# A change to a kernel

A Trainium2 kernel in Tile. Each change is traced through the code before it is run; then its result is given, and at the end why.

## The inputs

From the reference program:

~~~python
D_MODEL = 1024
BATCH = 1
SEQ = 1024
DEPTH = 2
CHUNK = 64
SB_HEADS = 8
SB_HEAD_DIM = D_MODEL // 16
SB_WIDTH = SB_HEADS * SB_HEAD_DIM
SB_BLOCK = 128
HG_HEAD_DIM = D_MODEL // 8
HG_HEADS = 4
HG_WIDTH = HG_HEADS * HG_HEAD_DIM
HG_CHUNK = CHUNK // 4
MIX_WIDTH = SB_WIDTH + HG_WIDTH
IN_WIDTH = 3 * SB_WIDTH + 4 * HG_WIDTH
SPLIT_POINTS = (SB_WIDTH, 2 * SB_WIDTH, 3 * SB_WIDTH,
                3 * SB_WIDTH + HG_WIDTH, 3 * SB_WIDTH + 2 * HG_WIDTH,
                3 * SB_WIDTH + 3 * HG_WIDTH)
CONV_WIDTH = 31
D_FF = 4 * D_MODEL
N_AB = (DEPTH + 1) // 2
N_CONV = DEPTH // 2
RMS_EPS = 1e-6
LN_EPS = 1e-5
kernel_name = "hybrid_stickbreak_hgrn2_conformer_trunk"
_first_inputs = setup_inputs
_narrow_inputs = setup_inputs
~~~

The reference program's inputs, by name, type and shape:

~~~text
x: float32 [1, 1024, 1024]
norm_mix_g: float32 [2, 1024]
norm_ffn_g: float32 [2, 1024]
w_in_ab: float32 [1, 1024, 3584]
w_out_ab: float32 [1, 1024, 1024]
hg_lb_logits: float32 [3, 512]
hg_norm_g: float32 [1, 4, 128]
conv_w_glu: float32 [1, 1024, 2048]
conv_b_glu: float32 [1, 2048]
conv_w_dw: float32 [1, 31, 1024]
conv_b_dw: float32 [1, 1024]
conv_ln_g: float32 [1, 1024]
conv_ln_b: float32 [1, 1024]
conv_w_pw: float32 [1, 1024, 1024]
conv_b_pw: float32 [1, 1024]
w_ff1: float32 [2, 1024, 4096]
w_ff2: float32 [2, 4096, 1024]
final_norm_g: float32 [1024]
~~~

## The kernel

This version passes the check below.

~~~python
from contextlib import ExitStack
import concourse.bass as bass
import concourse.tile as tile
from concourse import mybir
from concourse.masks import make_identity
from concourse._compat import with_exitstack
F32 = mybir.dt.float32
F32R = mybir.dt.float32r
BF16 = mybir.dt.bfloat16
AF = mybir.ActivationFunctionType
ALU = mybir.AluOpType
PSUM = bass.MemoryType.PSUM
P = 128
D = 1024
T = 1024
H = 512
KT = D // P
FT = 32
NTAP = 31
HALO = NTAP - 1
TOKENS = (
    "v0a B S qk1a qk0a f0a q0a g0a i0a i0b v0b qk0b q0b qk1b g0b f0b qk2a qk2b v1a v1b qk3a f1a q1b "
    "q1a qk3b i1b f1b i1a g1b g1a qk4a qk4b v2a v2b f2a q2a qk5a qk5b i2a f3a q3a g2a i3a g3a qk7a "
    "f2b qk6a v3a L4 q2b L0 i2b L5 g2b L1 qk6b L2 X qk7b L6 v3b L7 p5 p2 p0 p3 p4 p1 p6 p7 L3 "
    "o5 o2 o0 o3 o4 o1 o6 o7 q3b N i3b "
    "f3b g3b m m m m m m m m m m m m m m m m ")
A_SPANS = [
    (4, 7, 9.5, 12.5), (3, 8, 13, 13.2), (17, 18, 18, 20), (18.5, 21, 24, 29.5), (31, 33, 33.5, 37),
    (35.5, 37.5, 37.5, 41.9), (46.5, 49, 55, 63), (48.5, 52, 67, 76)
]
G_SPANS = [
    (4.5, 8), (14, 19), (22, 28), (26, 32), (34.5, 40), (54, 60), (39, 43), (69, 79)
]
GF = 8
XW = 2
Z_PANELS = (2, 3)
PRIO, SPRIO = 400, 800
V_MIX, V_FFN, V_LB, V_HGN = 0, 16, 32, 44
V_BGLU, V_DW, V_BDW, V_LNG, V_LNB, V_BPW, V_FIN = 48, 64, 312, 320, 328, 336, 344
NV = 352
@with_exitstack
def kernel_body(
    ctx: ExitStack,
    tc: tile.TileContext,
    xT: bass.AP,
    vecs: bass.AP,
    w_in: bass.AP,
    w_out: bass.AP,
    w_glu: bass.AP,
    w_pw: bass.AP,
    w_ff1: bass.AP,
    w_ff2: bass.AP,
    out: bass.AP,
):
    nc = tc.nc
    PE, ACT, DVE, POOL = nc.tensor, nc.scalar, nc.vector, nc.gpsimd
    const = ctx.enter_context(tc.tile_pool(name="const", bufs=1))
    wp = ctx.enter_context(tc.tile_pool(name="wp", bufs=3))
    up = ctx.enter_context(tc.tile_pool(name="up", bufs=16))
    hx = ctx.enter_context(tc.tile_pool(name="hx", bufs=2 * KT))
    tp = ctx.enter_context(tc.tile_pool(name="tp", bufs=2))
    pm = ctx.enter_context(tc.tile_pool(name="pm", bufs=2, space=PSUM))
    vec = const.tile([P, NV], F32, name="vec")
    nc.scalar.dma_start(vec[:, :V_BGLU], vecs[:, :V_BGLU])
    ones = const.tile([P, 2], F32, name="ones")
    DVE.memset(ones, 1.0)
    nhalf = const.tile([P, 4], F32, name="nhalf")
    POOL.memset(nhalf, -0.5)
    one = tp.tile([P, H], F32, tag="sq", name="one")[:, :P]
    make_identity(nc, one)
    identr = const.tile([P, P], F32R, name="identr")
    ACT.activation(identr, one, AF.Copy)
    ident = identr.bitcast(F32)
    onesr = const.tile([P, P], F32R, name="onesr")
    DVE.memset(onesr.bitcast(F32), 1.0)
    const.tile([P, 96], F32, name="align")
    o_dram = [tc.dram_tile([P, T], F32, name=f"o_dram{i}") for i in range(KT)]
    def panel(src, n, hl=None):
        raw = wp.tile([P, KT * P], F32, tag="wraw", name="wraw", bufs=2)
        to = raw[:, :n]
        nc.sync.dma_start(to if len(src.shape) == 2 else to.rearrange("p (g c) -> p g c", g=src.shape[1]), src)
        if hl is None:
            t = wp.tile([P, 2, KT * P], F32R, tag="whl", name="whl")
            hl = t[:, 0], t[:, 1]
        hi, lo = hl
        with tc.high_priority(offset=PRIO):
            ACT.activation(hi[:, :n], raw[:, :n], AF.Copy)
            DVE.tensor_tensor(lo[:, :n], raw[:, :n], hi[:, :n].bitcast(F32), ALU.subtract)
        return hi, lo
    def gemm(ps, hl, mov, koff=0, start=True, stop=True):
        n = len(mov)
        whi, wlo = hl
        for k in range(n):
            c = slice((k + koff) * P, (k + koff + 1) * P)
            hi, lo = mov[k]
            PE.matmul(ps, whi[:, c], hi, start=start and k == 0, stop=False)
            PE.matmul(ps, whi[:, c], lo, start=False, stop=False)
            PE.matmul(ps, wlo[:, c], hi, start=False, stop=stop and k == n - 1)
    def stats(pool, tag, src, count, eps, dst, wide=False):
        keep = isinstance(dst, int)
        n = (dst if keep else dst.shape[-1]) // P
        with tc.high_priority(offset=SPRIO):
            ps = pool.tile([P, H], F32, tag=tag, name="st")
            if wide:
                src = [y for x in src for y in split2(x)]
            by = onesr if wide else ones
            for c, i in [(c, i) for i in range(len(src)) for c in range(n)] if keep else \
                    [(c, i) for c in range(n) for i in range(len(src))]:
                PE.matmul(ps[:, 2 * c:2 * c + 2], src[i][:, c * P:(c + 1) * P], by[:, 0:2],
                          start=i == 0 and (c == 0 or not keep), stop=i == len(src) - 1, skip_group_check=True)
            m = tp.tile([P, 4], F32, tag="st_m", name="st_m")[:, :n]
            DVE.tensor_scalar(m, ps[:, 0:2 * n:2], 1.0 / count, eps, ALU.mult, ALU.add)
            r = tp.tile([P, 4], F32, tag="st_r", name="st_r")[:, :n]
            POOL.tensor_tensor(r, m, nhalf[:, :n], ALU.pow)
            t = tp.tile([P, 4], F32, tag="st_t", name="st_t")[:, :n]
            DVE.tensor_tensor(t, r, r, ALU.mult)
            DVE.scalar_tensor_tensor(t, t, -0.5, m, ALU.mult, ALU.mult)
            DVE.scalar_tensor_tensor(r, t, 1.5, r, ALU.add, ALU.mult)
            if keep:
                pb = pool.tile([P, H], F32, tag=tag, name="stb")
                for c in range(n):
                    PE.matmul(pb[:, c * P:(c + 1) * P], r[:, c:c + 1].broadcast_to([P, P]), ident,
                              start=True, stop=True, skip_group_check=True)
                return pb[:, :n * P]
            rr = tp.tile([P, 2, 4], F32R, tag="st_rr", name="st_rr")[:, :, :n]
            DVE.tensor_copy(rr[:, 0], r)
            DVE.tensor_tensor(rr[:, 1], r, rr[:, 0].bitcast(F32), ALU.subtract)
            pb = pool.tile([P, H], F32, tag=tag, name="stb")
            if wide:
                for i in range(2):
                    d = tp.tile([P, H], F32R, tag="sq", name="diag").rearrange("p (c q) -> p c q", c=4)[:, :n]
                    if i:
                        for c in range(n):
                            ACT.activation(d[:, c], ident, AF.Copy, scale=rr[:, i, c:c + 1].bitcast(F32))
                    else:
                        DVE.tensor_tensor(d, ident.unsqueeze(1).broadcast_to([P, n, P]),
                                          rr[:, i].bitcast(F32).unsqueeze(2).broadcast_to([P, n, P]), ALU.mult)
                    PE.matmul(pb[:, :n * P], onesr, d.rearrange("p c q -> p (c q)"), start=i == 0, stop=i == 1)
            else:
                for c in range(n):
                    for i in range(2):
                        PE.matmul(pb[:, c * P:(c + 1) * P], rr[:, i, c:c + 1].broadcast_to([P, P]), identr,
                                  start=i == 0, stop=i == 1, skip_group_check=True)
            ACT.activation(dst, pb[:, :n * P], AF.Copy)
    def split2(x):
        hi, lo = [tp.tile([P, H], F32R, tag="sq", name=f"s{i}")[:, :x.shape[-1]] for i in range(2)]
        ACT.activation(hi, x, AF.Copy)
        DVE.tensor_tensor(lo, x, hi.bitcast(F32), ALU.subtract)
        return [hi, lo]
    def colsum_sq(src, w=H, order=range(KT), two=False):
        acc = tp.tile([P, H], F32, tag="acc", name="acc", bufs=1)[:, :w]
        for i, k in enumerate(order):
            x = src(k)
            if i == 0:
                ACT.activation(acc, x, AF.Square)
            else:
                sq = tp.tile([P, H], F32, tag="sq", name="sq")[:, :w]
                ACT.activation(sq, x, AF.Square)
                if not two or i < KT - 1:
                    DVE.tensor_tensor(acc, acc, sq, ALU.add)
        return [acc, sq] if two else [acc]
    def split(t, x):
        ACT.activation(t[:, 0], x, AF.Copy)
        DVE.tensor_tensor(t[:, 1], x, t[:, 0].bitcast(F32), ALU.subtract)
    def utile(name):
        return up.tile([P, 2, H], F32R, tag="u", name=name)
    def parts(ts):
        return [(t[:, 0], t[:, 1]) for t in ts]
    def htile(name):
        return hx.tile([P, H], F32, tag="hx", name=name)
    def scaled(src, gcol, r):
        us = []
        for k in range(KT):
            t = tp.tile([P, H], F32, tag="sq", name="un")
            DVE.scalar_tensor_tensor(t, src(k), vec[:, gcol + k:gcol + k + 1], r, ALU.mult, ALU.mult)
            us.append(utile("u"))
            split(us[k], t)
        return parts(us)
    s1 = ctx.enter_context(ExitStack())
    tp.tile([P, 64], F32, tag="align", name="align", bufs=1)
    wk = s1.enter_context(tc.tile_pool(name="wk", bufs=1))
    for tag, n, bufs, dt in (("rm0", H, 1, F32), ("raw", H, 2, F32), ("ot", H, 2, F32), ("vn", T, 1, F32),
                             ("kd", T, 3, F32R), ("qs", H, 3, F32R), ("vh0", H, 2, F32R), ("vh1", H, 1, F32R),
                             ("ke", T, 3, F32), ("wt", T, 2, F32R), ("kn", H, 1, F32)):
        wk.tile([P, n], dt, tag=tag, name=tag, bufs=bufs)
    kl = [wk.tile([P, T], F32R, name=f"kl{h}") for h in range(2)]
    pz = s1.enter_context(tc.tile_pool(name="pz", bufs=2, space=PSUM))
    N_QK, N_V, N_F, N_Q, N_I, N_G = 0, 8, 12, 16, 20, 24
    wl = []
    def w_panel(n):
        for m, hl in wl:
            if m == n:
                return hl
        hl = panel(w_in[n], D)
        wl.append((n, hl))
        if len(wl) > 2:
            wl.pop(0)
        return hl
    xs = [[htile("xk") for _ in range(KT)] for _ in range(2)]
    def x_in(hf, k0=0):
        for k in range(k0, KT):
            nc.sync.dma_start(xs[hf][k], xT[:, k, hf * H:(hf + 1) * H])
            if hf == 0 and k == XW:
                w_panel(N_QK)
    raw = wp.tile([P, KT * P], F32, tag="wraw", name="wraw", bufs=2)
    t = wp.tile([P, 2, KT * P], F32R, tag="whl", name="whl")
    for i in range(2):
        c = slice(i * D // 2, (i + 1) * D // 2)
        nc.sync.dma_start(raw[:, c], w_in[N_V][:, c])
        with tc.high_priority(offset=PRIO):
            ACT.activation(t[:, 0, c], raw[:, c], AF.Copy)
            DVE.tensor_tensor(t[:, 1, c], raw[:, c], t[:, 0, c].bitcast(F32), ALU.subtract)
        if i == 0:
            nc.sync.dma_start(xs[0][0], xT[:, 0, 0:H])
    wl.append((N_V, (t[:, 0], t[:, 1])))
    x_in(0, 1)
    nc.sync.dma_start(vec[:, V_BGLU:], vecs[:, V_BGLU:])
    us = []
    for k in range(KT):
        us.append(utile("u"))
        g = vec[:, V_MIX + k:V_MIX + k + 1]
        with tc.high_priority(offset=PRIO):
            ACT.activation(us[k][:, 0], xs[0][k], AF.Copy, scale=g)
            DVE.scalar_tensor_tensor(us[k][:, 1], xs[0][k], g, us[k][:, 0].bitcast(F32), ALU.mult, ALU.subtract)
    u0 = [parts(us), None]
    rm0 = wk.tile([P, H], F32, tag="rm0", name="rm0")
    with tc.high_priority(offset=PRIO):
        stats(pz, "tr", colsum_sq(lambda k: xs[0][k], order=(7, 0, 1, 2, 3, 4, 5, 6), two=True), D, 1e-6, rm0)
    def norm1():
        rm1 = wk.tile([P, H], F32, tag="ot", name="rm1", bufs=2)
        stats(pz, "tr", colsum_sq(lambda k: xs[1][k], two=True), D, 1e-6, rm1)
        u0[1] = scaled(lambda k: xs[1][k], V_MIX, rm1)
    lg = vec[:, V_LB:V_LB + 12].rearrange("p (r h) -> p r h", r=3)
    lb = const.tile([P, 4], F32, name="lb")
    lbc = const.tile([P, 4], F32, name="lbc")
    mx = wk.tile([P, 4], F32, tag="tot", name="lbmx")
    ex = wk.tile([P, 3, 4], F32, tag="rtot", name="lbex")
    DVE.tensor_tensor(mx, lg[:, 0], lg[:, 1], ALU.max)
    DVE.tensor_tensor(mx, mx, lg[:, 2], ALU.max)
    for r in range(3):
        DVE.tensor_tensor(ex[:, r], lg[:, r], mx, ALU.subtract)
    ACT.activation(ex, ex, AF.Exp)
    DVE.tensor_tensor(mx, ex[:, 0], ex[:, 1], ALU.add)
    DVE.tensor_tensor(mx, mx, ex[:, 2], ALU.add)
    DVE.reciprocal(mx, mx)
    DVE.tensor_tensor(lb, ex[:, 0], mx, ALU.mult)
    DVE.tensor_scalar(lbc, lb, -1.0, 1.0, ALU.mult, ALU.add)
    cmask = wk.tile([P, P], BF16, name="cmask")
    POOL.memset(cmask, 1.0)
    POOL.affine_select(cmask, cmask, pattern=[[1, P]], compare_op=ALU.is_ge, fill=0.0,
                       base=0, channel_multiplier=-1)
    cm = cmask.rearrange("p (b s) -> p b s", s=32)
    POOL.affine_select(cm, cm, pattern=[[-32, 4], [0, 32]], compare_op=ALU.is_ge,
                       fill=0.0, base=0, channel_multiplier=1)
    done, begun = set(), []
    def proj(n, hf, turn=False):
        if len(begun) in Z_PANELS:
            ps = pz.tile([P, H], F32, tag="z", name="mmz")
        else:
            ps = pm.tile([P, H], F32, tag="mm", name="mm")
        begun.append(n)
        gemm(ps, w_panel(n), u0[hf])
        if hf and not turn:
            return ps
        raw = wk.tile([P, H], F32, tag="raw", name="raw", bufs=2)
        with tc.high_priority(offset=PRIO):
            if hf:
                ACT.activation(raw, ps, AF.Copy)
            else:
                DVE.tensor_tensor(raw, ps, rm0, ALU.mult)
            if turn:
                if turn is not True:
                    raw = turn(raw)
                for c in range(4):
                    PE.transpose(ps[:, c * P:(c + 1) * P], raw[:, c * P:(c + 1) * P], ident)
                return ps.rearrange("p (c f) -> p c f", c=4)
        return raw
    POOL.memset(kl[0][64:128].bitcast(F32), 0.0)
    POOL.memset(kl[1][0:64].bitcast(F32), 0.0)
    qs, kd, vn, vh, vl, vx = {}, {}, {}, {}, {}, {}
    def v_proj(pr, hf):
        if hf == 0:
            vn[pr] = wk.tile([P, KT, P], F32, tag="vn", name="vn")
            vl[pr] = wk.tile([P, KT], F32, tag="vl", name="vl", bufs=2)
            vx[pr] = wk.tile([P, KT], F32, tag="vx", name="vx", bufs=2)
        def differ(v):
            dv = wk.tile([P, H], F32, tag="raw", name="dv", bufs=2)
            DVE.tensor_tensor(dv[:, 1:], v[:, :-1], v[:, 1:], ALU.subtract)
            if hf == 0:
                DVE.tensor_scalar(dv[:, 0:1], v[:, 0:1], -1.0, None, ALU.mult)
            else:
                DVE.tensor_tensor(dv[:, 0:1], vl[pr][:, 3:4], v[:, 0:1], ALU.subtract)
            DVE.tensor_copy(vl[pr][:, 4 * hf:4 * hf + 4], v[:, P - 1::P])
            for a, b in ((slice(0, 64), slice(64, 128)), (slice(64, 128), slice(0, 64))):
                DVE.tensor_copy(vx[pr][a, 4 * hf:4 * hf + 4], v[b, P - 1::P])
            return dv
        pt = proj(N_V + pr, hf, turn=differ)
        with tc.high_priority(offset=PRIO):
            ACT.activation(vn[pr][:, 4 * hf:4 * hf + 4], pt, AF.Copy)
    def qk_proj(hd, hf):
        assert hd < 2 or (hd // 2 - 1, 1, hd % 2) in done
        if hf == 0:
            kd[hd] = wk.tile([P, T], F32R, tag="kd", name="kd", bufs=3)
        qs[hd, hf] = wk.tile([P, H], F32R, tag="qs", name="qs", bufs=3)
        a, b = (slice(0, 64), slice(64, 128)) if hd % 2 == 0 else (slice(64, 128), slice(0, 64))
        tk = slice(hf * H, (hf + 1) * H)
        ps = proj(N_QK + hd, hf)
        with tc.high_priority(offset=PRIO):
            ACT.activation(kd[hd][b, tk], ps[b], AF.Copy)
            ACT.activation(qs[hd, hf][a], ps[a], AF.Copy)
            DVE.tensor_tensor(kl[hd % 2][a, tk], ps[b], kd[hd][b, tk].bitcast(F32), ALU.subtract)
            DVE.tensor_tensor(qs[hd, hf][b], ps[a], qs[hd, hf][a].bitcast(F32), ALU.subtract)
        nc.gpsimd.dma_start(kd[hd][a, tk], kd[hd][b, tk])
    def v_split(hd, hf):
        h = hd % 2
        t = wk.tile([P, 4, P], F32R, tag=f"vh{hf}", name="vh", bufs=2 - hf)
        hi, lo = t[:, :, 64 * h:64 * h + 64], t[:, :, 64 - 64 * h:128 - 64 * h]
        src = vn[hd // 2][:, 4 * hf:4 * hf + 4, 64 * h:64 * h + 64]
        ACT.activation(hi, src, AF.Copy)
        DVE.tensor_tensor(lo, src, hi.bitcast(F32), ALU.subtract)
        vh[hd, hf] = t
    def attn(hd, hf):
        rows = slice(0, 64) if hd % 2 == 0 else slice(64, 128)
        other = slice(64, 128) if hd % 2 == 0 else slice(0, 64)
        live = {}
        def weights(i):
            nk = (i + 1) * P
            ke = wk.tile([P, T], F32, tag="ke", name="ke", bufs=3)
            q = slice((i % 4) * P, (i % 4 + 1) * P)
            for c0 in range(0, nk, H):
                w = min(H, nk - c0)
                z = pz.tile([P, H], F32, tag="z", name="z")
                PE.matmul(z[:, :w], qs[hd, hf][:, q], kd[hd][:, c0:c0 + w], start=True, stop=False)
                PE.matmul(z[:, :w], qs[hd, hf][:, q], kl[hd % 2][:, c0:c0 + w], start=False, stop=True)
                ACT.activation(ke[:, c0:c0 + w], z[:, :w], AF.Sigmoid, scale=-0.125)
            POOL.affine_select(ke[:, nk - P:nk], ke[:, nk - P:nk], pattern=[[-1, P]], compare_op=ALU.is_gt,
                               fill=1.0, base=0, channel_multiplier=1)
            kr = ke[:, 0:nk][:, ::-1]
            DVE.tensor_tensor_scan(kr, kr, kr, 1.0, ALU.mult, ALU.min)
            live[i] = ke
        def apply(g, nb, b0):
            qo = g * 256
            i0 = 4 * hf + 2 * g
            pt = pz.tile([P, H], F32, tag="tr", name="wtr")
            pairs = [(0, 0), (0, 1), (1, 0), (1, 1)]
            last = b0 == nb - 2
            if last:
                pairs.remove((1, 0))
            for x, (b, i) in enumerate(pairs):
                PE.transpose(pt[:, x * P:(x + 1) * P],
                             live[i0 + i][:, (b0 + b) * P:(b0 + b + 1) * P], ident)
            n = len(pairs) * P
            wt = wk.tile([P, 2, H], F32R, tag="wt", name="wt", bufs=2)
            ACT.activation(wt[:, 0, :n], pt[:, :n], AF.Copy)
            DVE.tensor_tensor(wt[:, 1, :n], pt[:, :n], wt[:, 0, :n].bitcast(F32), ALU.subtract)
            def mul(b, part, start, stop):
                o = P if last and b == 1 else 0
                PE.matmul(live["av"][:, qo + o:qo + 256], vh[hd, (b0 + b) // 4][:, (b0 + b) % 4, :],
                          wt[:, part, b * 256:b * 256 + 256 - o],
                          start=start, stop=stop, skip_group_check=not (start or stop))
            mul(0, 0, last, False)
            mul(1, 0, False, False)
            mul(1, 1, False, False)
            mul(0, 1, False, b0 == 0)
        def begin():
            v_split(hd, hf)
            live["av"] = pz.tile([P, H], F32, tag="av", name="av")
        def end():
            ot = wk.tile([P, H], F32, tag="ot", name="ot", bufs=2)
            for c in range(4):
                cc = slice(c * P, (c + 1) * P)
                ACT.activation(ot[rows, cc], live["av"][other, cc], AF.Identity,
                               bias=vx[hd // 2][other, 4 * hf + c:4 * hf + c + 1])
            DVE.tensor_tensor(ot[rows], live["av"][rows], ot[rows], ALU.add)
            done.add((hd // 2, hf, hd % 2))
            nc.scalar.dma_start(o_dram[hd // 2][rows, hf * H:(hf + 1) * H], ot[rows])
        steps = [begin]
        for g in range(2):
            i0 = 4 * hf + 2 * g
            steps += [lambda i=i0: weights(i), lambda i=i0 + 1: weights(i)]
            steps += [lambda g=g, nb=i0 + 2, b0=b0: apply(g, nb, b0) for b0 in range(i0, -1, -2)]
        return steps + [end]
    two = lambda t: t.rearrange("p (b two) -> p b two", two=2)
    bc = lambda t, n, s: t.unsqueeze(2).broadcast_to([P, n, s])
    hin, carry = {}, {}
    def hg_proj(hd, what, hf):
        n = {"f": N_F, "q": N_Q, "i": N_I, "g": N_G}[what] + hd
        src = proj(n, hf, turn=what == "i")
        t = htile("h" + what)
        with tc.high_priority(offset=PRIO):
            if what == "f":
                ACT.activation(t, src, AF.Sigmoid)
                ACT.activation(t, t, AF.Identity, scale=lbc[:, hd:hd + 1], bias=lb[:, hd:hd + 1])
            elif what == "q":
                ACT.activation(t, src, AF.Copy)
            elif what == "i":
                t = t.rearrange("p (c v) -> p c v", c=4)
                ACT.activation(t, src, AF.Copy)
            elif what == "g":
                ACT.activation(t, src, AF.Sigmoid)
                DVE.tensor_tensor(t, t, src, ALU.mult)
        hin[hd, what, hf] = t
    def hg(hd, hf, dst):
        L = {}
        def gates():
            ff, qd = hin[hd, "f", hf], hin[hd, "q", hf]
            pp = L["pp"] = htile("hp")
            b16 = lambda t: t.rearrange("p (b s) -> p b s", s=16)
            POOL.memset(pp, 0.0)
            DVE.tensor_copy(b16(pp)[:, :, 0], b16(ff)[:, :, 0])
            DVE.memset(b16(ff)[:, :, 0], 0.0)
            DVE.tensor_tensor_scan(pp, ff, pp, 1.0, ALU.mult, ALU.add)
            tot = wk.tile([P, 32], F32, tag="tot", name="tot")
            DVE.tensor_copy(tot, b16(pp)[:, :, 15])
            rr = wk.tile([P, H], F32, tag="kn", name="rest")
            POOL.memset(rr, 0.0)
            POOL.memset(b16(rr)[:, :, 15], 1.0)
            back = rr[:, 0:H - 1][:, ::-1]
            DVE.tensor_tensor_scan(back, ff[:, 1:H][:, ::-1], back, 1.0, ALU.mult, ALU.add)
            DVE.tensor_tensor(qd, qd, pp, ALU.mult)
            DVE.tensor_copy(b16(ff)[:, :, 0], b16(pp)[:, :, 0])
            ACT.activation(ff, ff, AF.Copy, scale=-1.0, bias=1.0)
            L["rtot"] = wk.tile([P, 32], F32, tag="rtot", name="rtot")
            DVE.reciprocal(L["rtot"], tot)
            DVE.tensor_tensor(ff, ff, rr, ALU.mult)
            L["tots"] = [tot]
            for lv in range(3):
                n = 16 >> lv
                x = wk.tile([P, n], F32, tag=f"tot{n}", name="tots")
                DVE.tensor_tensor(x, two(L["tots"][-1])[:, :, 0], two(L["tots"][-1])[:, :, 1], ALU.mult)
                L["tots"].append(x)
        def scores(s=None):
            ff, qd = hin[hd, "f", hf], hin[hd, "q", hf]
            z = pz.tile([P, 4, P], F32, tag="z", name="zs")
            for c in range(4):
                cc = slice(c * P, (c + 1) * P)
                to, q = z[:, c], qd[:, cc]
                if s is not None:
                    to = to[:, :P // 2]
                    q = q.rearrange("p (b two s) -> p b two s", two=2, s=s)[:, :, 1]
                PE.matmul(to, ff[:, cc], q, start=True, stop=True, skip_group_check=True)
            return z
        def level0():
            ff, qd, tot = hin[hd, "f", hf], hin[hd, "q", hf], L["tots"][0]
            b32 = lambda t: t.rearrange("p (b two s) -> p b two s", two=2, s=16)
            rtot = two(L["rtot"])
            DVE.tensor_tensor(b32(qd)[:, :, 0], b32(qd)[:, :, 0], bc(rtot[:, :, 0], 16, 16), ALU.mult)
            DVE.tensor_tensor(b32(ff)[:, :, 1], b32(ff)[:, :, 1], bc(rtot[:, :, 1], 16, 16), ALU.mult)
            L["sT"] = L["pp"].rearrange("p (c q) -> p c q", c=4)
            z = scores()
            DVE.tensor_tensor(L["sT"], z, cmask.unsqueeze(1).broadcast_to([P, 4, P]), ALU.mult)
            w32 = lambda t: t.rearrange("p (b s) -> p b s", s=32)
            DVE.tensor_tensor(w32(qd), w32(qd), bc(two(tot)[:, :, 0], 16, 32), ALU.mult)
            DVE.tensor_tensor(w32(ff), w32(ff), bc(two(tot)[:, :, 1], 16, 32), ALU.mult)
        def level(lv):
            ff, qd, sT = hin[hd, "f", hf], hin[hd, "q", hf], L["sT"]
            s = 16 << lv
            z = scores(s)
            for b in range(0, P, 2 * s):
                ACT.activation(sT[b:b + s, :, b + s:b + 2 * s], z[b:b + s, :, b // 2:b // 2 + s], AF.Copy)
            nb = H // (2 * s)
            qv = qd.rearrange("p (b two s) -> p b two s", two=2, s=s)
            kv = ff.rearrange("p (b two s) -> p b two s", two=2, s=s)
            tv = two(L["tots"][lv])
            DVE.tensor_tensor(qv[:, :, 1], qv[:, :, 1], bc(tv[:, :, 0], nb, s), ALU.mult)
            DVE.tensor_tensor(kv[:, :, 0], kv[:, :, 0], bc(tv[:, :, 1], nb, s), ALU.mult)
        def state():
            ff, iv = hin[hd, "f", hf], hin[hd, "i", hf]
            pt = pz.tile([P, 4, P], F32, tag="tr", name="ktr")
            for c in range(4):
                PE.transpose(pt[:, c], ff[:, c * P:(c + 1) * P], ident)
            kn = wk.tile([P, H], F32, tag="kn", name="kn").rearrange("p (c d) -> p c d", c=4)
            ACT.activation(kn, pt, AF.Copy)
            n = 4 if hf == 0 else 3
            kv = pz.tile([P, 4, P], F32, tag="tr", name="kv")
            for c in range(n):
                PE.matmul(kv[:, c], kn[:, c], iv[:, c], start=True, stop=True, skip_group_check=True)
            before = [carry[hd] if hf else None]
            st = tp.tile([P, H], F32, tag="sq", name="state").rearrange("p (c v) -> p c v", c=4)
            for c in range(n):
                if c == 3:
                    carry[hd] = new = wk.tile([P, P], F32, tag=f"carry{hd % 2}", name="carry")
                else:
                    new = st[:, c]
                if before[-1] is None:
                    DVE.tensor_copy(new, kv[:, c])
                else:
                    DVE.scalar_tensor_tensor(new, before[-1], L["tots"][3][:, c:c + 1], kv[:, c],
                                             ALU.mult, ALU.add)
                before.append(new)
            L["before"] = before
        def output():
            qd, iv, before = hin[hd, "q", hf], hin[hd, "i", hf], L["before"]
            av = pz.tile([P, 4, P], F32, tag="av", name="ho")
            for c in range(4):
                PE.matmul(av[:, c], iv[:, c], L["sT"][:, c], start=True, stop=before[c] is None)
                if before[c] is not None:
                    PE.matmul(av[:, c], before[c], qd[:, c * P:(c + 1) * P], start=False, stop=True)
            L["av"] = av.rearrange("p c q -> p (c q)")
            sq = tp.tile([P, H], F32, tag="sq", name="hsq")
            ACT.activation(sq, L["av"], AF.Square)
            L["rh"] = wk.tile([P, H], F32, tag="ot", name="hrh", bufs=2)
            stats(pz, "tr", [sq], P, 1e-6, L["rh"])
        def finish():
            rh = L["rh"]
            DVE.scalar_tensor_tensor(rh, L["av"], vec[:, V_HGN + hd:V_HGN + hd + 1], rh, ALU.mult, ALU.mult)
            DVE.tensor_tensor(rh, rh, hin[hd, "g", hf], ALU.mult)
            dst(rh)
        return [gates, level0, lambda: level(1), lambda: level(2), state, output, finish]
    def spread(*spans):
        todo = [(a + (b - a) * (i + 0.5) / len(x), j, i) for j, (x, a, b) in enumerate(spans)
                for i in range(len(x))]
        for _, j, i in sorted(todo):
            spans[j][0][i]()
    ht = [[None] * KT, [None] * KT]
    def hs(hf):
        return lambda k: ht[hf][k]
    def o_out(k, hf):
        def put(t):
            done.add((k, hf))
            nc.scalar.dma_start(o_dram[k][:, hf * H:(hf + 1) * H], t)
        return put
    def load_o(hf, k):
        assert all(d in done for d in ([(k, hf)] if k > 3 else [(k, hf, 0), (k, hf, 1)])), (hf, k)
        raw = tp.tile([P, H], F32, tag="acc", name="oraw", bufs=1)
        nc.scalar.dma_start(raw, o_dram[k][:, hf * H:(hf + 1) * H])
        ou[hf, k] = utile("ou")
        split(ou[hf, k], raw)
    def project(w, u, hf, bias=None, ns=range(KT), part=None):
        for n in ns:
            if part is None:
                hl = panel(w[n], D)
            else:
                c = slice(part.start * P, part.stop * P)
                hl = panel(w[n].rearrange("p (g c) -> p g c", g=2)[:, :, c], 2 * (c.stop - c.start))
            ps = pm.tile([P, H], F32, tag="mm", name="mm")
            gemm(ps, hl, u)
            d = hs(hf)(n)
            done.add(("o", n))
            with tc.high_priority(offset=PRIO):
                if bias is None:
                    DVE.tensor_tensor(d, d, ps, ALU.add)
                else:
                    DVE.scalar_tensor_tensor(d, ps, vec[:, bias + n:bias + n + 1], d, ALU.add, ALU.add)
    ou = {}
    def load_x(hf):
        for n in range(KT):
            ht[hf][n] = htile("ht")
            nc.scalar.dma_start(ht[hf][n], xT[:, n, hf * H:(hf + 1) * H])
    late = []
    def mm():
        return late[3].tile([P, H], F32, tag="mm2", name="mm2", bufs=4) if late else \
            pm.tile([P, H], F32, tag="mm", name="mm")
    def norm(hf, gcol):
        acc = colsum_sq(hs(hf))
        if late:
            r = rt()
            stats(late[3], "st", acc, D, 1e-6, r, wide=True)
        else:
            r = wk.tile([P, H], F32, tag="rm0", name="rbc0")
            stats(pz, "tr", acc, D, 1e-6, r)
        return scaled(hs(hf), gcol, r)
    def rt():
        return late[0].tile([P, H], F32, tag="rbc", name="rbc", bufs=2)
    def mlp_norm(layer, hf):
        return norm(hf, V_FFN + 8 * layer)
    def mlp(layer, hf, u, last=None):
        held = {}
        w2 = lambda n, hl=None: panel(w_ff2[layer, n, :, f0 * P:(f0 + GF) * P], GF * P, hl)
        for f0 in range(0, FT, GF):
            hid = []
            for f in range(f0, f0 + GF):
                hl = panel(w_ff1[layer, f], D)
                ps = mm()
                gemm(ps, hl, u)
                with tc.high_priority(offset=PRIO):
                    if late:
                        t = late[0].tile([P, H], F32, tag="relu", name="relu")
                        hh = late[1].tile([P, 2, H], F32R, tag="hid", name="hid")
                        s = late[0].tile([P, H], F32, tag="sqr", name="sqr")
                    else:
                        t = wk.tile([P, H], F32, tag="raw", name="relu", bufs=2)
                        hh = utile("hid")
                        s = wk.tile([P, H], F32, tag="raw", name="sqr", bufs=2)
                    ACT.activation(t, ps, AF.Relu)
                    ACT.activation(hh[:, 0], t, AF.Square)
                    ACT.activation(s, t, AF.Square)
                    DVE.tensor_tensor(hh[:, 1], s, hh[:, 0].bitcast(F32), ALU.subtract)
                hid.append(hh)
                if last is not None and f >= FT - 4:
                    n = f - FT + 4
                    held[n] = [utile("w2").rearrange("p a b -> p (a b)") for _ in range(2)]
                    w2(n, held[n])
                yield
            if last is not None and f0 == FT - GF:
                break
            for n in range(KT):
                hl = w2(n)
                ps = mm()
                gemm(ps, hl, parts(hid))
                d = hs(hf)(n)
                with tc.high_priority(offset=PRIO):
                    DVE.tensor_tensor(d, d, ps, ALU.add)
                yield
        if last is None:
            return
        for q in range(2):
            tk = slice(q * H // 2, (q + 1) * H // 2)
            order = (7, 6, 5, 0, 1, 2, 3, 4) if q else range(KT)
            for n in order:
                if n > 3 and (q == 0 or n == 4):
                    held[n] = w2(n)
                ps = mm()[:, :H // 2]
                gemm(ps, held[n], [(hi[:, tk], lo[:, tk]) for hi, lo in parts(hid)])
                d = hs(hf)(n)[:, tk]
                with tc.high_priority(offset=PRIO):
                    DVE.tensor_tensor(d, d, ps, ALU.add)
                yield
            last(tk, order)
    ms = []
    def ou_parts(hf, ks=range(KT)):
        return parts([ou[hf, k] for k in ks])
    O_PARTS = {"p": ((0, 1, 2, 4, 5, 6), slice(0, 3)), "o": ((3, 7), slice(3, 4))}
    def first_norm():
        assert all(("o", n) in done for n in range(KT))
        ms.append(mlp(0, 0, mlp_norm(0, 0)))
    gemms = []
    place = 0
    for name in TOKENS.split():
        f, n = name[0], name[1:]
        if f == "L":
            step = lambda k=int(n): load_o(0, k)
        elif f == "X":
            step = lambda: load_x(0)
        elif f == "B":
            step = lambda: x_in(1)
        elif f == "S":
            step = norm1
        elif f == "N":
            step = first_norm
        elif f == "m":
            step = lambda: next(ms[0])
        elif f in O_PARTS:
            step = lambda n=int(n), ks=O_PARTS[f][0], p=O_PARTS[f][1]: \
                project(w_out, ou_parts(0, ks), 0, ns=[n], part=p)
        else:
            f, n, hf = name[:-2], int(name[-2]), "ab".index(name[-1])
            if f == "v":
                step = lambda n=n, hf=hf: v_proj(n, hf)
            elif f == "qk":
                step = lambda n=n, hf=hf: qk_proj(n, hf)
            else:
                step = lambda f=f, n=n, hf=hf: hg_proj(n, f, hf)
        gemms.append(([step], place, place + 1))
        place += 0 if f in "LXNBS" else len(O_PARTS[f][0]) / KT if f in O_PARTS else 1
    spans = gemms
    for hd, (a, b, c, d) in enumerate(A_SPANS):
        spans += [(attn(hd, 0), a, b), (attn(hd, 1), c, d)]
    for n, (a, b) in enumerate(G_SPANS):
        spans.append((hg(n // 2, n % 2, o_out(4 + n // 2, n % 2)), a, b))
    spread(*spans)
    s1.close()
    tq = ctx.enter_context(tc.tile_pool(name="tq", bufs=2))
    hid_p = ctx.enter_context(tc.tile_pool(name="hid", bufs=9))
    cv = ctx.enter_context(tc.tile_pool(name="cv", bufs=1))
    pm2 = ctx.enter_context(tc.tile_pool(name="pm2", bufs=1, space=PSUM))
    late += [tq, hid_p, cv, pm2]
    halo = cv.tile([P, KT, HALO], F32, name="halo")
    def glu(hf, u, c):
        hl = panel(w_glu[KT + c], D)
        pg = pm.tile([P, H], F32, tag="mm", name="pg")
        gemm(pg, hl, u)
        hl = panel(w_glu[c], D)
        pa = pm.tile([P, H], F32, tag="mm", name="pa")
        gemm(pa, hl, u)
        a = cv.tile([P, HALO + H], F32, tag="ay", name="a", bufs=9)
        tg = tq.tile([P, H], F32, tag="tg", name="tg", bufs=1)
        with tc.high_priority(offset=PRIO):
            ACT.activation(tg, pg, AF.Sigmoid, bias=vec[:, V_BGLU + KT + c:V_BGLU + KT + c + 1])
            DVE.scalar_tensor_tensor(a[:, HALO:], pa, vec[:, V_BGLU + c:V_BGLU + c + 1], tg, ALU.add, ALU.mult)
            if hf == 0:
                POOL.memset(a[:, :HALO], 0.0)
                POOL.tensor_copy(halo[:, c], a[:, H:H + HALO])
            else:
                POOL.tensor_copy(a[:, :HALO], halo[:, c])
        return a
    def conv(a, c):
        y = cv.tile([P, HALO + H], F32, tag="ay", name="y", bufs=9)
        y = y[:, :H]
        w = lambda j: vec[:, V_DW + c * NTAP + j:V_DW + c * NTAP + j + 1]
        DVE.tensor_scalar(y, a[:, 0:H], w(0), vec[:, V_BDW + c:V_BDW + c + 1], ALU.mult, ALU.add)
        for j in range(1, NTAP):
            DVE.scalar_tensor_tensor(y, a[:, j:j + H], w(j), y, ALU.mult, ALU.add)
        return y
    def ln_silu(ys):
        acc = tp.tile([P, H], F32, tag="acc", name="lacc", bufs=1)
        DVE.tensor_tensor(acc, ys[0], ys[1], ALU.add)
        for c in range(2, KT):
            DVE.tensor_tensor(acc, acc, ys[c], ALU.add)
        ps = pm2.tile([P, H], F32, tag="st", name="mean")
        for i, x in enumerate(split2(acc)):
            PE.matmul(ps, onesr, x, start=i == 0, stop=i == 1)
        mu = tp.tile([P, H], F32, tag="sq", name="mu")
        ACT.activation(mu, ps, AF.Copy, scale=1.0 / D)
        for c in range(KT):
            DVE.tensor_tensor(ys[c], ys[c], mu, ALU.subtract)
        r = rt()
        stats(pm2, "st", colsum_sq(lambda c: ys[c]), D, 1e-5, r, wide=True)
        res = []
        for c in range(KT):
            DVE.tensor_tensor(ys[c], ys[c], r, ALU.mult)
            DVE.tensor_scalar(ys[c], ys[c], vec[:, V_LNG + c:V_LNG + c + 1],
                              vec[:, V_LNB + c:V_LNB + c + 1], ALU.mult, ALU.add)
            sg = tp.tile([P, H], F32, tag="sq", name="sg")
            ACT.activation(sg, ys[c], AF.Sigmoid)
            DVE.tensor_tensor(sg, ys[c], sg, ALU.mult)
            res.append(utile("cu"))
            split(res[c], sg)
        return parts(res)
    def pw(cu, hf):
        project(w_pw, cu, hf, V_BPW)
    def final(hf, tk=slice(0, H), order=range(KT)):
        w = tk.stop - tk.start
        src = lambda k: ht[hf][k][:, tk]
        side = ()
        if w < H:
            acc = colsum_sq(src, w, order, two=True)
            if tk.stop == H:
                side = order[1:6:2]
                for k in side:
                    g = vec[:, V_FIN + k:V_FIN + k + 1]
                    POOL.tensor_scalar(src(k), src(k), g, 1.0, ALU.mult, ALU.mult)
            r = stats(pm2, "st", acc, D, 1e-6, w)
            if side:
                rs = rt()[:, :w]
                ACT.activation(rs, r, AF.Copy)
        else:
            r = rt()
            stats(pm2, "st", colsum_sq(src, w, order), D, 1e-6, r, wide=True)
        for k in order:
            o = src(k)
            if k in side:
                POOL.tensor_tensor(o, o, rs, ALU.mult)
                nc.sync.dma_start(out[:, k, hf * H + tk.start:hf * H + tk.stop], o)
                continue
            DVE.scalar_tensor_tensor(o, o, vec[:, V_FIN + k:V_FIN + k + 1], r, ALU.mult, ALU.mult)
            nc.scalar.dma_start(out[:, k, hf * H + tk.start:hf * H + tk.stop], o)
    def steps(gen, n=None):
        for _ in range(n if n is not None else 1000):
            if next(gen, gen) is gen:
                break
    def glu_conv(hf, u, gen, skip):
        ys = []
        for c in range(KT):
            a = glu(hf, u, c)
            ys.append(conv(a, c))
            if c >= skip:
                steps(gen, 4)
        steps(gen, 4 * skip)
        return ys
    m = ms[0]
    load_x(1)
    for k in (4, 5, 6, 0, 1, 2, 7, 3):
        steps(m, 1)
        load_o(1, k)
    steps(m, 8)
    project(w_out, ou_parts(1), 1)
    steps(m, 16)
    ub = mlp_norm(0, 1)
    steps(m)
    ug = norm(0, V_MIX + 8)
    m = mlp(0, 1, ub)
    steps(m, 8)
    ys = glu_conv(0, ug, m, 0)
    cu = ln_silu(ys)
    steps(m)
    ug = norm(1, V_MIX + 8)
    pw(cu, 0)
    ua = mlp_norm(1, 0)
    m = mlp(1, 0, ua)
    ys = glu_conv(1, ug, m, 3)
    cu = ln_silu(ys)
    steps(m, 24)
    pw(cu, 1)
    ub = mlp_norm(1, 1)
    steps(m)
    final(0)
    steps(mlp(1, 1, ub, lambda tk, order: final(1, tk, order)))
def _panels(w):
    import numpy as np
    k, n = w.shape
    return np.ascontiguousarray(w.reshape(k // P, P, n // P, P).transpose(2, 1, 0, 3).reshape(n // P, P, k))
def _cols(v):
    import numpy as np
    return np.ascontiguousarray(v.reshape(-1, P).T)
def layout(inputs):
    import numpy as np
    a = {k: np.asarray(v) for k, v in inputs.items()}
    cols = []
    for hd in range(8):
        qk = [np.arange(64) + 64 * hd, np.arange(64) + 512 + 64 * hd]
        cols += qk if hd % 2 == 0 else qk[::-1]
    cols = np.concatenate(cols + [np.arange(512) + c for c in (1024, 2048, 1536, 2560, 3072)])
    dw = a["conv_w_dw"][0].T.reshape(KT, P, NTAP).transpose(1, 0, 2).reshape(P, KT * NTAP)
    vecs = np.concatenate([
        _cols(a["norm_mix_g"]), _cols(a["norm_ffn_g"]), _cols(a["hg_lb_logits"]), _cols(a["hg_norm_g"]),
        _cols(a["conv_b_glu"]), dw, _cols(a["conv_b_dw"]), _cols(a["conv_ln_g"]), _cols(a["conv_ln_b"]),
        _cols(a["conv_b_pw"]), _cols(a["final_norm_g"])], axis=1)
    return {
        "xT": np.ascontiguousarray(a["x"][0].T.reshape(KT, P, T).transpose(1, 0, 2)),
        "vecs": np.ascontiguousarray(vecs),
        "w_in": _panels(a["w_in_ab"][0][:, cols]),
        "w_out": _panels(a["w_out_ab"][0]),
        "w_glu": _panels(a["conv_w_glu"][0]),
        "w_pw": _panels(a["conv_w_pw"][0]),
        "w_ff1": np.stack([_panels(w) for w in a["w_ff1"]]),
        "w_ff2": np.stack([_panels(w) for w in a["w_ff2"]]),
    }
def kernel(**inputs):
    import numpy as np
    import concourse.bacc as _bacc
    import concourse.tile as _tile
    from concourse import mybir as _mybir
    from concourse.bass_utils import run_bass_kernel_spmd as _run
    nc = _bacc.Bacc("TRN2", target_bir_lowering=False, num_devices=1)
    arrays = layout(inputs)
    args = [nc.dram_tensor(k, v.shape, _mybir.dt.from_np(v.dtype), kind="ExternalInput").ap()
            for k, v in arrays.items()]
    args.append(nc.dram_tensor("outT", (P, KT, T), F32, kind="ExternalOutput").ap())
    with _tile.TileContext(nc, schedule_with_timeline_sim=True) as tc:
        kernel_body(tc, *args)
    r = _run(nc, [arrays], core_ids=[0])
    got = r.results[0]["outT"]
    return np.ascontiguousarray(got.transpose(2, 1, 0).reshape(1, T, D))
~~~

## The check

Each version is built for the chip and then run in the instruction-level simulator with its race detector on. The run must end, and the outputs must be finite and agree with the reference within bounds. A version can fail by a data race, a semaphore race, a deadlock, NaN or inf, wrong values, a read of memory that it has not written, or a refusal by the build. The simulator fills memory that was never written with NaN and refuses most reads of bytes that still belong to an earlier tile. Tile gives a tile its slot at its first write; tiles of one tag take their slots in the order in which the code first writes them, while other ready work may be reordered; a deadlock over slots is found when the kernel is built.

## Change 1, to the kernel above

~~~diff
--- before.py
+++ after.py
@@ -21,15 +21,14 @@
 TOKENS = (
     "v0a B S qk1a qk0a f0a q0a g0a i0a i0b v0b qk0b q0b qk1b g0b f0b qk2a qk2b v1a v1b qk3a f1a q1b "
     "q1a qk3b i1b f1b i1a g1b g1a qk4a qk4b v2a v2b f2a q2a qk5a qk5b i2a f3a q3a g2a i3a g3a qk7a "
-    "f2b qk6a v3a L4 q2b L0 i2b L5 g2b L1 qk6b L2 X qk7b L6 v3b L7 p5 p2 p0 p3 p4 p1 p6 p7 L3 "
-    "o5 o2 o0 o3 o4 o1 o6 o7 q3b N i3b "
-    "f3b g3b m m m m m m m m m m m m m m m m ")
+    "f2b qk6a v3a L4 q2b L0 i2b L5 g2b L1 "
+    "L2 X L6 L7 p5 p2 p0 p3 p4 p1 p6 p7 q3b L3 o5 o2 o0 o3 o4 o1 o6 o7 i3b N f3b g3b qk6b v3b qk7b m m m m m m m m m m m m m m m m m m m m m m m m ")
 A_SPANS = [
     (4, 7, 9.5, 12.5), (3, 8, 13, 13.2), (17, 18, 18, 20), (18.5, 21, 24, 29.5), (31, 33, 33.5, 37),
-    (35.5, 37.5, 37.5, 41.9), (46.5, 49, 55, 63), (48.5, 52, 67, 76)
+    (35.5, 37.5, 37.5, 41.9), (45.5,49,62.5,74),(47,53,65,84)
 ]
 G_SPANS = [
-    (4.5, 8), (14, 19), (22, 28), (26, 32), (34.5, 40), (54, 60), (39, 43), (69, 79)
+    (4.5, 8), (14, 19), (22, 28), (26, 32), (34.5, 40), (53,60),(39,43),(66,84)
 ]
 GF = 8
 XW = 2
@@ -765,7 +764,7 @@
         load_o(1, k)
     steps(m, 8)
     project(w_out, ou_parts(1), 1)
-    steps(m, 16)
+    steps(m, 8)
     ub = mlp_norm(0, 1)
     steps(m)
     ug = norm(0, V_MIX + 8)
~~~

### Trace

1. The diff, hunk by hunk.
 - `TOKENS`: `qk6b`, `v3b` and `qk7b` move behind `g3b`; the `L`, `X`, `p`, `q3b` and `o` tokens come earlier; `m` goes from 16 to 24. Touched tags: `u`, `hx`, `qs`, `kd`, `vn`, `raw`, `acc`.
 - `A_SPANS`: heads 6 and 7 become (45.5,49,62.5,74) and (47,53,65,84). Touched tags: `ke`, `wt`, `vh1`, and PSUM `z`, `tr`, `av`.
 - `G_SPANS`: entries 5 and 7 become (53,60) and (66,84). Touched tags: `hx`, `kn`, `ot`, `tr`, `av`.
 - `steps(m, 16)` becomes `steps(m, 8)`.

2. Places. A gemm token counts 1, `p` 0.75, `o` 0.25, and the letters L X N B S count 0. `v3a` keeps 45, and L2, X, L6 and L7 land on 49. The `p` tokens run 49 to 55. Then `q3b` 55, L3 56, `o` 56 to 58, `i3b` 58, N 59, `f3b` 59, `g3b` 60, `qk6b` 61, `v3b` 62, `qk7b` 63, and `m` from 64 to 88. A single-step token sorts at place + 0.5.

3. Is anything read before it is written? `attn(6,1)` has 13 steps, and its begin sorts at 62.94, after `v3b` at 62.5 and `qk6b` at 61.5. `attn(7,1)` begins at 65.73, after `qk7b` at 63.5. L3 at 56.5 follows `attn(7,0)`, which is over by 53. N at 59.5 follows the last `o` at 58.25, so `first_norm`'s assert holds.

4. Does the `m` change break `u` (16 slots)? The 24 tokens cover block 0 and the eight ff1 steps of block 1, whose `hh=utile("hid")` fills eight slots beside the eight of the norm. `load_o(1,k)` then needs slots while `steps(m, 1)` runs ff2 of block 1. Those eight gemms need only `wraw`, `whl` and `mm2`, no `u` or `acc`, so `hid` is released without the loads. The count 24+8+8+8 = 48 matches the former 16+8+8+16.

5. `hx` (16 slots): eight `ht` from X, four inputs of head 2, its `hp`, then `q3b` and `i3b` make 15. `f3b` makes at most 16. Head 2 finishes at 59.5, ahead of `g3b`. This fits.

6. The overlap of heads 6 and 7, second half. Before the change they ran 55 to 63 and 67 to 76, apart; now they run 62.5 to 74 and 65 to 84. The step widths are 11.5/13 and 19/13.
 - Head 6: weights(4) 63.83, (5) 64.71, applies 65.60, 66.48, 67.37, weights(6) 68.25, (7) 69.13, applies 70.02, 70.90, 71.79, 72.67, end 73.56.
 - Head 7: begin 65.73, weights(4) 67.19, (5) 68.65, applies 70.12, 71.58, 73.04.

7. Does `tag="ke", name="ke", bufs=3` hold this order? First writes of the tag: 6w4, 6w5, 7w4 fill the three slots. 6w6 takes a slot freed by head 6's first three applies (through 67.37), and 7w5 takes the other. At 69.13, 6w7 finds the slots held by 7w4, 6w6 and 7w5.

8. Who can free one? 6w6 is read by head 6's four applies, each of which also transposes 6w7 (`live[i0 + i]` for i = 0 and 1). Those applies pass through two `tr` slots and two `wt` slots, and they cannot finish without 6w7. 7w4 and 7w5 are freed only by head 7's three applies.

9. Can head 7's applies run ahead? The apply of head 6 at 70.02 precedes head 7's at 70.12 in code. Its `pt` can take a `tr` slot with the 6w6 transpose, but its next transpose needs 6w7, so `ACT.activation(wt[:, 0, :n], ...)` cannot run. Tiles of tag `wt` are first written in code order, so head 7's `wt` waits behind it, and its `pt` stays held as well. The third `tr` tile is refused. 6w7 waits on 7w4/7w5, they wait on head 7's applies, and those wait on an apply that needs 6w7. The cycle is closed.

10. A second pressure on the same place: `tag=f"vh{hf}"` with `bufs=2 - hf` gives `vh1` one slot. `vh[7,1]` at 65.73 must wait until head 6's apply at 70.90, the last to read `vh[6,1]`, so head 7's `mul` calls cannot run before that either, and their `wt` would be held. This strengthens the cycle.

11. Is an older overlap the same? Heads 0 and 1 at (4,7) and (3,8) also fill `ke`, when 0w1 sorts at 4.83. There head 1's apply at 4.94 comes before head 0's at 5.17 and frees two slots, so no cycle forms. The difference is the order of the applies.

12. `av` holds two tiles (head 6 and head 7; `ho` at 80.14 comes after 73.56), which fits. No unordered access or wrong index was found. The one fault is the slot cycle on `ke`, `wt` and `tr`, set by code order and so present on every schedule. The forecast is a deadlock found when the kernel is built.

Verdict before the run: it deadlocks (chance of passing: 4 in 100).

### Result

The version deadlocked.

~~~text
DeadlockException: Deadlock detected!
Tile oraw_6421 (needed by I-6422, InstDMACopy from kernel.py::525) is waiting for a slot of tag 'acc' of pool 'tp' (bufs=1); all of that tag's slots are held by oraw_6385.
Tile ht_6344 (needed by I-6345, InstDMACopy from kernel.py::548) is waiting for a slot of tag 'hx' of pool 'hx' (bufs=16); all of that tag's slots are held by hf_4933, hg_4969, hi_4773, hp_5268, hq_4594, ht_4257, ht_4259, ht_4261, ht_4263, ht_4265, ht_4267, ht_4269, ht_4271, ht_6338, ht_6340, ht_6342.
Tile vh_5202 (needed by I-5203, InstActivation from kernel.py::318) is waiting for a slot of tag 'vh1' of pool 'wk' (bufs=1); all of that tag's slots are held by vh_5051.
Tile ke_5403 (needed by I-5407, InstActivation from kernel.py::334) is waiting for a slot of tag 'ke' (without tag= or offset=, a tile's tag is its name) of pool 'wk' (bufs=3); all of that tag's slots are held by ke_5255, ke_5340, ke_5390.
Tile zs_5455 (needed by I-5456, InstMatmult from kernel.py::440) is waiting for a slot of tag 'z' of pool 'pz' (bufs=2); all of that tag's slots are held by z_5404, z_5408.
Tile wtr_5522 (needed by I-5523, InstMatmult from kernel.py::349) is waiting for a slot of tag 'tr' of pool 'pz' (bufs=2); all of that tag's slots are held by wtr_5463, wtr_5474.
Tile whl_6464 (needed by I-6465, InstActivation from kernel.py::86) is waiting for a slot of tag 'whl' (without tag= or offset=, a tile's tag is its name) of pool 'wp' (bufs=3); all of that tag's slots are held by whl_6356, whl_6392, whl_6428.
Tile ou_6387 (needed by I-6388, InstActivation from kernel.py::162) is waiting for a slot of tag 'u' of pool 'up' (bufs=16); all of that tag's slots are held by hid_6036, hid_6073, hid_6122, hid_6169, hid_6206, hid_6243, hid_6280, hid_6317, u_4865, u_4870, u_4875, u_4880, u_4885, u_4890, u_4895, u_4900.
[cut]
~~~

## Trying a fix

Steps 7 to 10 found this: ke_5403 is 6w7, facing ke_5255 (7w4), ke_5340 (6w6) and ke_5390 (7w5); wtr_5463 and wtr_5474 are the 70.02 and 70.12 applies, and vh_5202 waits on vh_5051. Head 7's second half must begin after head 6's ends at 73.56.

~~~diff
--- before.py
+++ after.py
@@ -26,5 +26,5 @@
 A_SPANS = [
     (4, 7, 9.5, 12.5), (3, 8, 13, 13.2), (17, 18, 18, 20), (18.5, 21, 24, 29.5), (31, 33, 33.5, 37),
-    (35.5, 37.5, 37.5, 41.9), (45.5,49,62.5,74),(47,53,65,84)
+    (35.5, 37.5, 37.5, 41.9), (45.5,49,62.5,74),(47,53,74,84)
 ]
 G_SPANS = [
~~~

Head 7 now begins at 74.38 and ends at 83.62, so each head's second half uses `ke`, `wt` and `vh1` alone. `av` holds head 7 beside `ho`, two in all. The main remaining risk is `load_o(1, k)`: its `ou` tiles wait for eight `hid` in `u`, but block 1's ff2 gemms need no `u` slot. No space total changes, so a pass is likely. Chance of passing: 88 in 100.

The patched version passed the check.

The run confirms that keeping the two second halves apart removes the deadlock, and that the `u` waits of `load_o(1, k)`, forecast as the main risk, clear; nothing was run on a chip. The patch cures the fault for the check. The bound in the try, the end of head 6 at 73.56, is sufficient but not necessary: head 6 last uses `ke` and `wt` in its apply at 72.67. The patch gives up only the overlap of the second halves of heads 6 and 7, one part of the change, and keeps the token order, the 24 `m` tokens, `G_SPANS` and `steps(m, 8)`. No hunk was tested alone.

## Why change 1 failed

The deciding rule comes from the checker's description: tiles of one tag are first written in code order, whatever other ready work is reordered. A full tag is therefore safe only if the release of a holder does not depend, directly or through other tags, on the tile that waits for its slot. Before the change, the second halves of heads 6 and 7 ran at 55 to 63 and 67 to 76, so they never competed for `ke`, `wt` or `vh1`.

On a chip. The build stops while the instructions are being ordered, so no program exists and nothing reaches a chip.

The trace in hindsight. Steps 7 to 10 decided it: the slot cycle follows from the code order. The result settles the refused sixth `ke`, the refused third `tr` and the single `vh1` slot. The `wt` link in step 9 is not in the uncut part of the message and stays likely. The patched version still has one `vh1` slot, but head 6's last product now sorts before head 7's begin. It also keeps the changed `m` count, in line with step 4.

To carry over. When steps that share tags are moved so that they overlap, list the first writes of each shared tag in sorted order. Where a tag is full, follow what releases its holders, through the other tags too, and check that some holder can be released without the tile that waits for the slot. A wait on the way is harmless if it can end without that tile.
